# Dense feed-forward gate and up projections: half-step weight units, paired high/low moving operand, and a split PSUM sum on ScalarE and VectorE

A Trainium2 kernel in raw Bass, reviewed for correctness before it was run.

## The reference

~~~python
import jax, jax.numpy as jnp
from jax import lax
import numpy as np
D_MODEL = 1024
BATCH = 1
SEQ = 256
DEPTH = 2
GRID_W = 64
NA_HEADS = 8
NA_HEAD_DIM = 64
NA_WIDTH = NA_HEADS * NA_HEAD_DIM
NA_KH_MAX = 8
NA_KW = 16
FN_GROUPS = 8
FN_GROUP_DIM = 64
FN_WIDTH = FN_GROUPS * FN_GROUP_DIM
LRU_BLOCKS = 8
LRU_BLOCK_DIM = 64
LRU_WIDTH = LRU_BLOCKS * LRU_BLOCK_DIM
LRU_C = 8.0
CONV_W = 4
CONV_PAD_LEFT = 2
N_BRANCH = 3
BRANCH_WIDTH = 512
SPLITS = [NA_WIDTH, 2 * NA_WIDTH, 3 * NA_WIDTH, 3 * NA_WIDTH + FN_WIDTH,
          3 * NA_WIDTH + FN_WIDTH + LRU_WIDTH, 3 * NA_WIDTH + FN_WIDTH + 2 * LRU_WIDTH]
IN_COLS = 3 * NA_WIDTH + FN_WIDTH + 2 * LRU_WIDTH + N_BRANCH * D_MODEL
D_FF = 3 * D_MODEL
N_EXPERTS = 8
TOP_K = 2
D_FF_EXPERT = D_FF // TOP_K
N_DENSE = (DEPTH + 1) // 2
N_MOE = DEPTH // 2
RMS_EPS = 1e-6
kernel_name = 'hybrid_na_fnet_rglru_moe_encoder'
def rms_norm(x, g):
    xf = x.astype(jnp.float32)
    y = xf * lax.rsqrt(jnp.mean(xf * xf, axis=-1, keepdims=True) + RMS_EPS)
    return (y * g.astype(jnp.float32)).astype(x.dtype)
def neighbourhood_attention(q, k, v, rpb, rows):
    b, s, _ = q.shape
    kh = min(NA_KH_MAX, rows)
    def to_grid(t):
        return t.reshape(b, rows, GRID_W, NA_HEADS, NA_HEAD_DIM).transpose(0, 3, 1, 2, 4)
    qg, kg, vg = to_grid(q), to_grid(k), to_grid(v)
    cols = np.arange(GRID_W)
    col_start = np.clip(cols - NA_KW // 2, 0, GRID_W - NA_KW)
    col_idx = col_start[:, None] + np.arange(NA_KW)[None, :]
    col_off = col_idx - cols[:, None] + (NA_KW - 1)
    rpb_c = rpb.astype(jnp.float32)[:, :, col_off]
    scale = NA_HEAD_DIM ** -0.5
    def one_row(r):
        rs = jnp.clip(r - kh // 2, 0, rows - kh)
        k_band = lax.dynamic_slice_in_dim(kg, rs, kh, axis=2)
        v_band = lax.dynamic_slice_in_dim(vg, rs, kh, axis=2)
        q_row = lax.dynamic_index_in_dim(qg, r, axis=2, keepdims=False)
        k_win = k_band[:, :, :, col_idx, :]
        v_win = v_band[:, :, :, col_idx, :]
        row_off = rs + jnp.arange(kh) - r + (NA_KH_MAX - 1)
        bias = jnp.take(rpb_c, row_off, axis=1).transpose(0, 2, 1, 3)
        scores = jnp.einsum('bhcd,bhicjd->bhcij', q_row, k_win,
                            preferred_element_type=jnp.float32) * scale + bias[None]
        p = jax.nn.softmax(scores.reshape(b, NA_HEADS, GRID_W, kh * NA_KW), axis=-1)
        p = p.reshape(scores.shape).astype(v.dtype)
        return jnp.einsum('bhcij,bhicjd->bhcd', p, v_win)
    out = lax.map(one_row, jnp.arange(rows))
    return out.transpose(1, 0, 3, 2, 4).reshape(b, s, NA_WIDTH)
def fourier_mix(u):
    b, s, _ = u.shape
    ug = u.astype(jnp.float32).reshape(b, s, FN_GROUPS, FN_GROUP_DIM)
    f = jnp.fft.fft2(ug, axes=(1, 3), norm='ortho').real
    return f.reshape(b, s, FN_WIDTH).astype(u.dtype)
def centred_depthwise_conv(u, w, bias):
    s = u.shape[1]
    up = jnp.pad(u, ((0, 0), (CONV_PAD_LEFT, CONV_W - 1 - CONV_PAD_LEFT), (0, 0)))
    y = up[:, 0:s] * w[0]
    for t in range(1, CONV_W):
        y = y + up[:, t:t + s] * w[t]
    return y + bias
def block_diag(u, w, bias):
    b, s, _ = u.shape
    ub = u.reshape(b, s, LRU_BLOCKS, LRU_BLOCK_DIM)
    return jnp.einsum('bsnc,ncd->bsnd', ub, w).reshape(b, s, LRU_WIDTH) + bias
def rg_lru_direction(u, wa, ba, wx, bx, lam, reverse):
    s = u.shape[1]
    uf = u.astype(jnp.float32)
    r = jax.nn.sigmoid(block_diag(u, wa, ba).astype(jnp.float32))
    i = jax.nn.sigmoid(block_diag(u, wx, bx).astype(jnp.float32))
    log_a = -LRU_C * r * jax.nn.softplus(-lam.astype(jnp.float32))
    a = jnp.exp(log_a)
    mult = jnp.sqrt(-jnp.expm1(2.0 * log_a))
    first = s - 1 if reverse else 0
    mult = jnp.where((jnp.arange(s) == first)[None, :, None], jnp.ones_like(mult), mult)
    bterm = mult * i * uf
    def combine(c1, c2):
        a1, b1 = c1
        a2, b2 = c2
        return a1 * a2, a2 * b1 + b2
    _, h = lax.associative_scan(combine, (a, bterm), axis=1, reverse=reverse)
    return h
def recurrent_branch(u_x, u_gate, conv_w, conv_b, wa, ba, wx, bx, lam):
    c = centred_depthwise_conv(u_x, conv_w, conv_b)
    h = (rg_lru_direction(c, wa[0], ba[0], wx[0], bx[0], lam[0], False)
         + rg_lru_direction(c, wa[1], ba[1], wx[1], bx[1], lam[1], True))
    return (h * jax.nn.gelu(u_gate.astype(jnp.float32))).astype(u_x.dtype)
def hybrid_mixer(xn, rows, w_in, b_in, rpb, conv_w, conv_b, wa, ba, wx, bx, lam, w_branch, w_out):
    b, s, d = xn.shape
    proj = xn @ w_in + b_in
    q, k, v, u_f, u_x, u_g, gates = jnp.split(proj, SPLITS, axis=-1)
    y_a = neighbourhood_attention(q, k, v, rpb, rows)
    y_b = fourier_mix(u_f)
    y_c = recurrent_branch(u_x, u_g, conv_w, conv_b, wa, ba, wx, bx, lam)
    br = jnp.stack([y_a, y_b, y_c], axis=2)
    y_br = jnp.einsum('bskc,kcd->bskd', br, w_branch)
    g = jax.nn.sigmoid(gates.astype(jnp.float32)).reshape(b, s, N_BRANCH, d)
    merged = jnp.sum(g * y_br.astype(jnp.float32), axis=2).astype(xn.dtype)
    return merged @ w_out
def swiglu(x, w_gu, w_down):
    g, u = jnp.split(x @ w_gu, 2, axis=-1)
    return (jax.nn.silu(g) * u) @ w_down
def moe_swiglu(x, w_router, w_gu, w_down):
    b, s, d = x.shape
    xt = x.reshape(b * s, d)
    logits = (xt @ w_router).astype(jnp.float32)
    top_v, top_i = lax.top_k(logits, TOP_K)
    top_w = jax.nn.softmax(top_v, axis=-1)
    comb = jnp.sum(jax.nn.one_hot(top_i, N_EXPERTS, dtype=jnp.float32) * top_w[..., None], axis=1)
    y = jnp.zeros((b * s, d), jnp.float32)
    for e in range(N_EXPERTS):
        y = y + comb[:, e:e + 1] * swiglu(xt, w_gu[e], w_down[e]).astype(jnp.float32)
    return y.astype(x.dtype).reshape(b, s, d)
def setup_inputs(seed: int = 0) -> dict:
    key = jax.random.key(seed)
    ks = jax.random.split(key, 24)
    f32 = jnp.float32
    def nrm(kk, shape, scale):
        return jax.random.normal(kk, shape, f32) * scale
    a_c = jax.random.uniform(ks[11], (DEPTH, 2, LRU_WIDTH), f32, 0.9, 0.999)
    a_base = a_c ** (1.0 / LRU_C)
    lru_lambda = jnp.log(a_base) - jnp.log1p(-a_base)
    return {
        'x': nrm(ks[0], (BATCH, SEQ, D_MODEL), 1.0),
        'norm_mix_g': 1.0 + nrm(ks[1], (DEPTH, D_MODEL), 0.02),
        'w_in': nrm(ks[2], (DEPTH, D_MODEL, IN_COLS), D_MODEL ** -0.5),
        'b_in': nrm(ks[3], (DEPTH, IN_COLS), 0.02),
        'na_rpb': nrm(ks[4], (DEPTH, NA_HEADS, 2 * NA_KH_MAX - 1, 2 * NA_KW - 1), 0.02),
        'conv_w': nrm(ks[5], (DEPTH, CONV_W, LRU_WIDTH), CONV_W ** -0.5),
        'conv_b': nrm(ks[6], (DEPTH, LRU_WIDTH), 0.02),
        'lru_wa': nrm(ks[7], (DEPTH, 2, LRU_BLOCKS, LRU_BLOCK_DIM, LRU_BLOCK_DIM), LRU_BLOCK_DIM ** -0.5),
        'lru_ba': nrm(ks[8], (DEPTH, 2, LRU_WIDTH), 0.02),
        'lru_wx': nrm(ks[9], (DEPTH, 2, LRU_BLOCKS, LRU_BLOCK_DIM, LRU_BLOCK_DIM), LRU_BLOCK_DIM ** -0.5),
        'lru_bx': nrm(ks[10], (DEPTH, 2, LRU_WIDTH), 0.02),
        'lru_lambda': lru_lambda,
        'w_branch': nrm(ks[12], (DEPTH, N_BRANCH, BRANCH_WIDTH, D_MODEL), BRANCH_WIDTH ** -0.5),
        'w_out': nrm(ks[13], (DEPTH, D_MODEL, D_MODEL), D_MODEL ** -0.5),
        'norm_ffn_g': 1.0 + nrm(ks[14], (DEPTH, D_MODEL), 0.02),
        'ffn_w_gu': nrm(ks[15], (N_DENSE, D_MODEL, 2 * D_FF), D_MODEL ** -0.5),
        'ffn_w_down': nrm(ks[16], (N_DENSE, D_FF, D_MODEL), D_FF ** -0.5),
        'router_w': nrm(ks[17], (N_MOE, D_MODEL, N_EXPERTS), D_MODEL ** -0.5),
        'moe_w_gu': nrm(ks[18], (N_MOE, N_EXPERTS, D_MODEL, 2 * D_FF_EXPERT), D_MODEL ** -0.5),
        'moe_w_down': nrm(ks[19], (N_MOE, N_EXPERTS, D_FF_EXPERT, D_MODEL), D_FF_EXPERT ** -0.5),
        'final_g': 1.0 + nrm(ks[20], (D_MODEL,), 0.02),
    }
def reference(x, norm_mix_g, w_in, b_in, na_rpb, conv_w, conv_b, lru_wa, lru_ba, lru_wx, lru_bx,
              lru_lambda, w_branch, w_out, norm_ffn_g, ffn_w_gu, ffn_w_down, router_w, moe_w_gu,
              moe_w_down, final_g):
    rows = x.shape[1] // GRID_W
    h = x
    for l in range(DEPTH):
        xn = rms_norm(h, norm_mix_g[l])
        h = h + hybrid_mixer(xn, rows, w_in[l], b_in[l], na_rpb[l], conv_w[l], conv_b[l],
                             lru_wa[l], lru_ba[l], lru_wx[l], lru_bx[l], lru_lambda[l],
                             w_branch[l], w_out[l])
        xn = rms_norm(h, norm_ffn_g[l])
        if l % 2 == 0:
            h = h + swiglu(xn, ffn_w_gu[l // 2], ffn_w_down[l // 2])
        else:
            h = h + moe_swiglu(xn, router_w[l // 2], moe_w_gu[l // 2], moe_w_down[l // 2])
    return rms_norm(h, final_g)
_drawn_inputs = setup_inputs
def setup_inputs(seed=0):
    import zlib
    import numpy as np
    out = dict(_drawn_inputs(seed))
    spreads = {}
    factors = {'na_rpb': 14.599, 'lru_ba': 26.001, 'lru_bx': 7.631, 'final_g': 8.692}
    for name, (base, spread) in spreads.items():
        noise = np.random.default_rng([zlib.crc32(name.encode()), seed]).standard_normal(out[name].shape)
        drawn = base * np.exp(spread * noise) if base else spread * noise
        out[name] = __import__('jax').numpy.asarray(drawn.astype(out[name].dtype))
    for name, factor in factors.items():
        out[name] = (out[name] * factor).astype(out[name].dtype)
    return out
~~~

## The kernel before

This version passed the check below.

Parts that the change does not touch are left out, as marked.

~~~python
import math
from contextlib import ExitStack
import numpy as np
import concourse.bass as bass
from concourse import mybir
F32 = mybir.dt.float32
F32R = mybir.dt.float32r
U32 = mybir.dt.uint32
I32 = mybir.dt.int32
ALU = mybir.AluOpType
ACT = mybir.ActivationFunctionType
AX_X = mybir.AxisListType.X
GELU_C = math.sqrt(2 / math.pi)
P = 128
SEQ, D = 256, 1024
TT = SEQ // P
KC = D // P
GRID_W = 64
ROWS = SEQ // GRID_W
HEADS, HD = 8, 64
KH_MAX, KW = 8, 16
BR = 512
BC = BR // P
IN_COLS = 3 * BR + BR + 2 * BR + 3 * D
D_FF = 3 * D
E, FE = 8, D_FF // 2
SCALE = HD ** -0.5
EPS = 1e-6
NEG = -1e30
BT_SLOTS = ROWS + 2
UNIT = 1024
RAW = 6
RAW_MOE = 18
RH = 4
RH_MOE = 6
AHEAD = RH - 1
AHEAD_MOE = RH_MOE - 1
UF, UX, Q, K, V, UG = 3, 4, 0, 1, 2, 5
GROUPS = [UF, UX, Q, K, V, UG] + list(range(6, 12))
GATE0 = 6
U_IN = 4 * len(GROUPS)
BRANCHES = [(dg, k) for dg in range(2) for k in (1, 2, 0)]
U_BR = 2 * len(BRANCHES)
U_OUT = KC
U_MIX = U_IN + U_BR + U_OUT
FF_STEPS = D_FF // 512
U_FF = 12 * FF_STEPS
FE_STEPS = FE // 512
U_EX = 12 * FE_STEPS
BASE_MIX = [0, U_MIX + U_FF]
BASE_FF = U_MIX
BASE_MOE = 2 * U_MIX + U_FF
AT_F1, AT_F2, AT_LF, AT_LB, AT_GELU, AT_ATT = 8, 12, 16, 25, 34, 28
AT_CONV = 9
UNITS_ATT = [(hp, t) for hp in range(HEADS // 2) for t in range(TT)]
NA = len(UNITS_ATT)
C_ID, C_TRI, C_ONE, C_IOTA, C_CC, C_MASK, C_DFT, C_I8, C_TOK = 0, 128, 256, 384, 640, 896, 960, 1472, 1480
C_COLS = 1484
FIRST_SLOTS = P // TT
# ... lines 60 to 85 left out
def build(nc, x, norm_mix_g, w_in, b_in, rpb, conv_w, conv_b, lru_wa, lru_ba, lru_wx, lru_bx,
          lru_lambda, w_branch, w_out, norm_ffn_g, ffn_w_gu, ffn_w_down, router_w, moe_w_gu,
          moe_w_down, final_g, consts, out):
    with ExitStack() as ctx:
        def sb(name, shape, dt=F32):
            return ctx.enter_context(nc.sbuf_tensor(name, shape, dt))
        def sem(name):
            return ctx.enter_context(nc.semaphore(name))
        raw = sb("raw", [P, RAW, UNIT])
        w_hi = sb("w_hi", [P, RH, UNIT], F32R)
        w_lo = sb("w_lo", [P, RH, UNIT], F32R)
        h = sb("h", [P, TT, D])
        xh = sb("xh", [P, KC, SEQ], F32R)
        xl = sb("xl", [P, KC, SEQ], F32R)
        yh = sb("yh", [P, 3 * BC, SEQ], F32R)
        yl = sb("yl", [P, 3 * BC, SEQ], F32R)
        gates = sb("gates", [P, 3 * KC, SEQ])
        gflat = gates[:, :, :].rearrange("p c s -> p (c s)")
        hn = gflat[:, 0:TT * D].rearrange("p (t d) -> p t d", t=TT)
        junk = gflat[:, TT * D:2 * TT * D].rearrange("p (t d) -> p t d", t=TT)
        rows_in = gflat[:, 5 * D:5 * D + 2 * P].rearrange("p (a b) -> p a b", a=2)
        xrow = gflat[:, 2 * D:3 * D]
        xt_full = gflat[:, 4 * D:6 * D]
        xt_3d = xt_full.rearrange("p (c s) -> p c s", c=KC)
        silu_t = gflat[:, 3 * D:4 * D]
        weighted = gflat[:, 5 * D:5 * D + P]
        prod_t = gflat[:, 4 * D:5 * D]
        W = BC * SEQ
        N_BIAS, N_UX = HEADS * BT_SLOTS * GRID_W, BC * (SEQ + 4)
        mix = sb("mix", [P, N_BIAS + 9 * W + N_UX])
        bias_t = mix[:, 0:N_BIAS].rearrange("p (s c) -> p s c", c=GRID_W)
        q_t, k_t, v_t, uf_t, ug_t, conv_t = (mix[:, N_BIAS + W * i:N_BIAS + W * i + W] for i in range(6))
        q_t, k_t, conv_t = (a.rearrange("p (c s) -> p c s", c=BC) for a in (q_t, k_t, conv_t))
        v_t = v_t.rearrange("p (t n) -> p t n", t=TT)
        lru = mix[:, N_BIAS + 6 * W:N_BIAS + 9 * W].rearrange("p (a n) -> p a n", a=3)
        ux_t = mix[:, N_BIAS + 9 * W:N_BIAS + 9 * W + N_UX].rearrange("p (c s) -> p c s", c=BC)
        row = sb("row", [P, D])
        p_t = sb("p_t", [P, 2, 2, SEQ])
# ... lines 124 to 139 left out
        hn_rows = nc.dram_tensor("hn_rows", (SEQ, D), F32, kind="Internal").ap()
# ... lines 141 to 144 left out
        ps = ctx.enter_context(nc.psum_tensor("ps", [P, 8, 512], F32))
# ... lines 146 to 150 left out
        NB = IN_COLS // P
        O_CW = 2 * NB
        O_CB = O_CW + 2 * 4 * BC
        O_BA = O_CB + 2 * BC
        O_BX = O_BA + 4 * BC
        O_LAM = O_BX + 4 * BC
        N_COL = O_LAM + 4 * BC
        O_SP, O_NSP, O_HBA, O_HBX, O_BQ, O_GB = 0, 16, 32, 48, 64, 72
# ... lines 159 to 193 left out
        eps_ok, bias_ok = sem("eps_ok"), sem("bias_ok")
        h_ready, squares, rms_ok, normed = sem("h_ready"), sem("squares"), sem("rms_ok"), sem("normed")
        xt_ps, xh_ok, xl_ok, acc_first = sem("xt_ps"), sem("xh_ok"), sem("xl_ok"), sem("acc_first")
        evac_a, evac_d = sem("evac_a"), sem("evac_d")
        f1_ps, ut_a, ut_d, f2_ps, yb_full, yb_h, yb_l = sem("f1_ps"), sem("ut_a"), sem("ut_d"), sem("f2_ps"), sem("yb_full"), sem("yb_h"), sem("yb_l")
        conv_ok, lru_ps, lru_tanh, lru_dec, mult_in, mult_ok, scanned = (
            sem("conv_ok"), sem("lru_ps"), sem("lru_tanh"), sem("lru_dec"), sem("mult_in"), sem("mult_ok"), sem("scanned"))
        gelu_in, gelu_t, yc_ok, yc_h, yc_l = sem("gelu_in"), sem("gelu_t"), sem("yc_ok"), sem("yc_h"), sem("yc_l")
        s_ps, s_max, p_exp, p_norm, pt_ps, pt_ok, av_ps, ya_h, ya_l = (
            sem("s_ps"), sem("s_max"), sem("p_exp"), sem("p_norm"), sem("pt_ps"), sem("pt_ok"), sem("av_ps"), sem("ya_h"), sem("ya_l"))
        merged, mh_ok, ml_ok = sem("merged"), sem("mh_ok"), sem("ml_ok")
        ft_ps = sem("ft_ps")
        silu_ok, prod_ok, ah_ok, al_ok, at_ps = sem("silu_ok"), sem("prod_ok"), sem("ah_ok"), sem("al_ok"), sem("at_ps")
        xt_a, xt_d, lg_ps, g_first, lg_d, w2_ok, mask_ok, comb_ok, pos_ps, cnt_ps, cnt_ok = (
            sem("xt_a"), sem("xt_d"), sem("lg_ps"), sem("g_first"), sem("lg_d"), sem("w2_ok"), sem("mask_ok"), sem("comb_ok"), sem("pos_ps"),
            sem("cnt_ps"), sem("cnt_ok"))
        gw_ok = sem("gw_ok")
        rows_out, token_ok, row_ps, row_ok, xr_in = sem("rows_out"), sem("token_ok"), sem("row_ps"), sem("row_ok"), sem("xr_in")
        g_ok, gth_ps, xgh_ok, xgl_ok, gt_ps, gt_ok, slot_zero, ysh_ok, ysl_ok, sc_ps, sc_add = (
            sem("g_ok"), sem("gth_ps"), sem("xgh_ok"), sem("xgl_ok"), sem("gt_ps"), sem("gt_ok"), sem("slot_zero"),
            sem("ysh_ok"), sem("ysl_ok"), sem("sc_ps"), sem("sc_add"))
        weighed = sem("weighed")
        half_down, half_sq, half_ok = sem("half_down"), sem("half_sq"), sem("half_ok")
        out_ok, stored = sem("out_ok"), sem("stored")
        dve_link, act_link = sem("dve_link"), sem("act_link")
        ACT_EVACS = [g not in (UF, V) for g in GROUPS] + [False] * len(BRANCHES)
        DVE_EVACS = [g < GATE0 for g in GROUPS] + [True] * len(BRANCHES)
# ... lines 221 to 262 left out
        def _(sp):
            def load(base, k, src, i=0, per=0):
                u = base + k
                ring = RAW_MOE if u >= BASE_MOE else RAW
                dst, arrived, _ = place(u)
                if u >= ring:
                    sp.wait_ge(lo_done, i * per + (u - ring + 1))
                sp.dma_start(dst.rearrange("p (k n) -> p k n", k=src.shape[1]), src).then_inc(arrived, 16)
            def square(w, r, c):
                return w[256 * r:256 * r + 256, 512 * c:512 * c + 512].rearrange("(k p) n -> p k n", p=P)
            def wide(w, r):
                return w[P * r:P * r + P, :].rearrange("(k p) n -> p k n", p=P)
            def load_tables(l, k):
# ... lines 276 to 281 left out
                elif 4 <= k < 4 + HEADS:
                    hd = k - 4
                    for r in range(2):
                        src = bass.AP(rpb.tensor, ((l * HEADS + hd) * (2 * KH_MAX - 1) + KH_MAX - ROWS + 1 - r) * P,
                                      [[1, GRID_W], [P, BT_SLOTS], [1, GRID_W]])
                        sp.dma_start(bias_t[r * GRID_W:(r + 1) * GRID_W, hd * BT_SLOTS:(hd + 1) * BT_SLOTS, :],
                                     src).then_inc(bias_in[hd // 2], 16)
            def load_vectors():
                sp.dma_start(rows_in[0:2 * NB, 0, :], b_in.rearrange("l (j p) -> (l j) p", p=P)).then_inc(vec_in, 16)
                r = 0
                for src, n in ((conv_w.rearrange("l t (m p) -> (l t m) p", p=P), O_CB - O_CW),
# ... lines 293 to 295 left out
                               (lru_lambda.rearrange("l d (m p) -> (l d m) p", p=P), 4 * BC)):
                    sp.dma_start(rows_in[r:r + n, 1, :], src).then_inc(vec_in, 16)
                    r += n
                sp.dma_start(cst[:, P:], consts[:, P:]).then_inc(const_in, 16)
# ... lines 300 to 316 left out
                        load(BASE_MIX[l], k, square(w_branch[l, b], r, dg))
                        k += 1
                for r in range(U_OUT):
                    load(BASE_MIX[l], k, wide(w_out[l], r))
                    k += 1
            def dense():
                gu, down = ffn_w_gu[0], ffn_w_down[0]
                for r in range(4):
                    load(BASE_FF, r, square(gu, r, 0))
                for r in range(4):
                    load(BASE_FF, 4 + r, square(gu, r, FF_STEPS))
                with sp.Fori(0, FF_STEPS - 1) as i:
                    for half in range(2):
                        for r in range(4):
                            c = (i + (1 + half * FF_STEPS)) * 512
                            src = gu[256 * r:256 * r + 256, bass.ds(c, 512)].rearrange("(k p) n -> p k n", p=P)
                            load(BASE_FF + 8, 4 * half + r, src, i, 12)
                    for r in range(4):
                        src = down[bass.ds(i * 512 + r * P, P), :].rearrange("(k p) n -> p k n", p=P)
                        load(BASE_FF + 8, 8 + r, src, i, 12)
                for r in range(4):
                    load(BASE_FF, U_FF - 4 + r, wide(down, 4 * (FF_STEPS - 1) + r))
            def experts(p):
                base = BASE_MOE + p * E * U_EX
                if p == 0:
                    sp.wait_ge(lo_done, BASE_MOE)
                with sp.Fori(0, E) as e:
                    k = 0
                    gu, dn = moe_w_gu[0, e], moe_w_down[0, e]
# ... lines 346 to 369 left out
        def _(pool):
            def load_row(src, offset, read=None, count=0):
                if read is not None:
                    pool.wait_ge(read, count)
                pool.dma_start(row[:, :], bass.AP(src.tensor, offset, [[0, P], [1, D]])).then_inc(row_in, 16)
            def mask_tables(l, hp):
                pool.wait_ge(const_in, 16)
# ... lines 377 to 379 left out
                pool.tensor_tensor(bias_t[:, n * hp:n * hp + n, :], bias_t[:, n * hp:n * hp + n, :], m,
                                   ALU.add).then_inc(bias_ok, 1)
            def mixer(l):
                load_row(b_in, l * IN_COLS + 2 * BR, normed, 2 * TT * (2 * l + 1))
# ... lines 384 to 395 left out
            for e in range(E):
                pool.wait_ge(row_ok, e + 1)
                pool.wait_ge(gth_ps, 2 * e + 2)
                pool.indirect_dma_start(xrow, None, hn_rows, bass.IndirectOffsetOnAxis(slot_row[:, 0:1], 0)).then_inc(xr_in, 16)
        @block.scalar
        def _(act):
            links = [0]
            def link(ins):
                links[0] += 1
                ins.then_inc(act_link, 1)
                act.wait_ge(act_link, links[0])
            def hi(base, k, i=0, per=0):
                u = base + k
                ring = RAW_MOE if u >= BASE_MOE else RAW
                src, arrived, count = place(u)
                act.wait_ge(arrived, 16 * (per // ring) * i + count)
                if u >= RH:
                    act.wait_ge(unit_used, i * per + last_reader(u))
# ... lines 414 to 464 left out
            def mixer(l):
                B = BASE_MIX[l]
# ... lines 467 to 481 left out
                for k in range(U_MIX):
# ... lines 483 to 517 left out
                    if k == AT_F2 + 1:
                        act.wait_ge(yb_full, l + 1)
                        act.activation(yhf[:, D:2 * D], lru[:, 2, :], ACT.Copy).then_inc(yb_h, 1)
                    for d, at in ((0, AT_LF), (1, AT_LB)):
                        if k == at or k == at + 1:
# ... lines 523 to 556 left out
                    if k == AT_GELU + 5:
                        act.wait_ge(yc_ok, l + 1)
                        act.activation(yhf[:, 2 * D:3 * D], lru[:, 1, :], ACT.Copy, scale=0.5).then_inc(yc_h, 1)
                    j = (k - AT_ATT) // 2 if (k - AT_ATT) % 2 == 0 else -1
                    if 2 <= j < NA + 2:
# ... lines 562 to 564 left out
                        act.activation(pt_t[:, :, :].rearrange("p h s -> p (h s)"), ps[:, 7, :],
                                       ACT.Copy).then_inc(pt_ok, 1)
                    if 0 <= j < NA:
                        act.wait_ge(s_max, NA * l + j + 1)
# ... lines 569 to 572 left out
                    if j >= 4 and j % 2 == 0 and j - 3 < NA:
                        hp = (j - 3) // 2
                        act.wait_ge(av_ps, NA * l + j - 2)
                        act.activation(yh[:, hp, :], ps[:, 6, 0:SEQ], ACT.Copy).then_inc(ya_h, 1)
                    for dg in range(2):
                        if k == U_IN + 6 * (dg + 1) + 1:
                            for b in range(2):
                                act.wait_ge(merged, 4 * l + 2 * dg + b + 1)
                                at = 1024 * dg + 512 * b
                                act.activation(xhf[:, at:at + 512], gflat[:, at:at + 512],
                                               ACT.Copy, scale=0.5).then_inc(mh_ok, 1)
                    if RH <= k + AHEAD < U_MIX:
                        hi(B, k + AHEAD)
            def step_hi(n, dst, i=0, per=0):
                for b in range(2):
                    act.wait_ge(prod_ok, 2 * i * per + (2 * n - 1 + b))
                    act.activation(dst[:, 512 * b:512 * b + 512], prod_t[:, 512 * b:512 * b + 512],
                                   ACT.Copy).then_inc(ah_ok, 1)
            def turned_hi():
                for t in range(TT):
                    act.wait_ge(ft_ps, t + 1)
                    act.activation(yh[:, 0:4, P * t:P * t + P], ps[:, 4 + t, :].rearrange("p (c s) -> p c s", c=4),
                                   ACT.Copy).then_inc(ah_ok, 1)
            def dense():
                B = BASE_FF
                enter(1, B)
                def silu(n, g_end, i=0):
                    act.wait_ge(unit_used, i * 12 + g_end)
                    if n > 1:
                        act.wait_ge(prod_ok, 2 * i + 2 * (n - 1))
                    for b in range(2):
                        act.activation(silu_t[:, 512 * b:512 * b + 512], ps[:, b, :], ACT.Silu).then_inc(silu_ok, 1)
                for k in range(RH, 8):
                    hi(B, k)
                silu(1, B + 4)
                for k in range(12):
                    hi(B + 8, k)
                    if k == 3:
                        turned_hi()
                    if k == 7:
                        silu(2, B + 12)
                with act.Fori(0, FF_STEPS - 2) as i:
                    for k in range(12):
                        hi(B + 20, k, i, 12)
                        if k == 2:
                            act.wait_ge(unit_used, i * 12 + (B + 20))
                            step_hi(2, yhf[:, 0:1024], i, 1)
                        if k == 7:
                            silu(3, B + 24, i)
                for k in range(4):
                    hi(B + U_FF - 4, k)
                    if k == 0:
                        step_hi(FF_STEPS, yhf[:, 1024:2048])
            def experts(p):
                B = BASE_MOE + p * E * U_EX
                def silu(e, s):
                    act.wait_ge(unit_used, e * U_EX + (B + (4, 12, 24)[s]))
                    act.wait_ge(prod_ok, e * FE_STEPS + (ff_count(p, 0, s) - 1))
                    act.activation(silu_t[:, 0:512], ps[:, 2 * (s % 2), :], ACT.Silu).then_inc(silu_ok, 1)
                def weighted_g(e):
                    act.wait_ge(g_ok, e + ((E + 1) * p + 1))
# ... lines 634 to 638 left out
                def gather_hi(n, e):
                    for b in range(2):
                        act.wait_ge(gth_ps, e * 2 + (2 * n + b + 1))
                        act.activation(xg_h[:, 512 * b:512 * b + 512], ps[:, 6 + b, :], ACT.Copy).then_inc(xgh_ok, 1)
                def rows_hi(n, e):
                    last = n % (E + 1) == 0
                    if not last:
                        act.wait_ge(unit_used, e * U_EX + B)
                    for b in range(2):
                        if last and b == 0:
                            act.wait_ge(half_down, p + 1)
                        if last and b == 1:
                            act.wait_ge(unit_used, B + E * U_EX)
                        ins = act.activation(ys_h[:, 512 * b:512 * b + 512], ps[:, 4 + b, :], ACT.Copy,
                                             scale=slot_w)
                        ins.then_inc(ysh_ok, 1)
                def product_hi(e, s):
                    act.wait_ge(at_ps, e * FE_STEPS + at_count(p, s))
                    o = 2048 + 512 * (s % 2)
                    act.activation(yhf[:, o:o + 512], ps[:, 2 * (s % 2), :], ACT.Copy).then_inc(ah_ok, 1)
                if p == 0:
                    norm_table(3)
                    for t in range(TT):
# ... lines 662 to 664 left out
                        act.activation(xt_3d[:, 0:4, P * t:P * t + P], ps[:, 4, :].rearrange("p (c s) -> p c s", c=4),
                                       ACT.Copy).then_inc(xt_a, 1)
                    hi(B, 2)
                    link(act.activation(table_in, eps_t[:, 0:1], ACT.Exp))
# ... lines 669 to 680 left out
                act.wait_ge(comb_ok, 1)
                def turn(e, last):
                    rows_hi((E + 1) * p + 1, e)
                    for k in range(AHEAD_MOE, U_EX + AHEAD_MOE):
# ... lines 685 to 694 left out
                        if k == 16 + AHEAD_MOE:
                            act.wait_ge(gt_ps, e + (E * p + 1))
                            act.activation(gt_t[:, :], ps[:, 6, 0:P], ACT.Copy).then_inc(gt_ok, 1)
                            act.activation(weighted, ps[:, 6, P:2 * P], ACT.Copy, accum_out=slot_w).then_inc(gt_ok, 1)
                        if k == 20 + AHEAD_MOE:
                            product_hi(e, 1)
# ... lines 701 to 734 left out
        def _(dve):
# ... lines 736 to 838 left out
            def mixer(l):
                B = BASE_MIX[l]
# ... lines 841 to 854 left out
                for k in range(U_MIX):
# ... lines 856 to 957 left out
                    for d, at in ((0, AT_LF), (1, AT_LB)):
                        t_buf = uf_t[:, :] if d else lru[:, 2, :]
                        if k == at + 5:
# ... lines 961 to 964 left out
                            dve.scalar_tensor_tensor(out=t_3d, in0=ux_in, scalar=1.0, in1=t_3d,
                                                     op0=ALU.add, op1=ALU.mult).then_inc(mult_in, 1)
                        if k == at + 3:
                            dve.wait_ge(lru_tanh, 2 * (2 * l + d + 1))
# ... lines 969 to 978 left out
                        if k == at + 8:
                            if d:
                                dve.tensor_tensor_scan(t_buf[:, ::-1], lru[:, 0, ::-1], lru[:, 1, ::-1], 0.0,
                                                       ALU.mult, ALU.add).then_inc(scanned, 1)
                            else:
                                dve.tensor_tensor_scan(t_buf, lru[:, 0, :], lru[:, 1, :], 0.0,
                                                       ALU.mult, ALU.add).then_inc(scanned, 1)
                    if k == AT_GELU + 0:
                        dve.wait_ge(scanned, 2 * l + 2)
# ... lines 988 to 997 left out
                    if k == AT_GELU + 4:
                        dve.wait_ge(gelu_t, l + 1)
                        dve.scalar_tensor_tensor(out=lru[:, 1, :], in0=lru[:, 0, :], scalar=1.0, in1=lru[:, 2, :],
                                                 op0=ALU.add, op1=ALU.mult).then_inc(yc_ok, 1)
                    if k == AT_GELU + 7:
                        dve.wait_ge(yc_h, l + 1)
# ... lines 1004 to 1007 left out
                    if U_IN < k <= U_IN + U_BR and (k - U_IN) % 2 == 0:
                        dg, br = BRANCHES[nb]
                        n = len(GROUPS) + nb
                        dve.wait_ge(unit_used, group_end(l, n))
                        dve.wait_ge(evac_a, evacs(ACT_EVACS, l, n))
                        for b in range(2):
# ... lines 1014 to 1018 left out
                        if nb % 3 == 2:
# ... lines 1020 to 1025 left out
                            for b in range(2):
                                at = 1024 * dg + 512 * b
                                dve.tensor_tensor(gflat[:, at:at + 512], gflat[:, at:at + 512],
                                                  gflat[:, 2048 + at:2048 + at + 512], ALU.add).then_inc(merged, 1)
                    for dg in range(2):
                        if k == U_IN + 6 * (dg + 1) + 1:
                            for b in range(2):
                                dve.wait_ge(mh_ok, 4 * l + 2 * dg + b + 1)
                                at = 1024 * dg + 512 * b
                                dve.scalar_tensor_tensor(out=xlf[:, at:at + 512], in0=gflat[:, at:at + 512], scalar=0.5,
                                                         in1=xhf[:, at:at + 512].bitcast(F32), op0=ALU.mult,
                                                         op1=ALU.subtract).then_inc(ml_ok, 1)
                    if RH <= k + AHEAD < U_MIX:
                        lo(B, k + AHEAD)
            def product(n, b_u, u_end, i=0, per=0, units=0):
                dve.wait_ge(unit_used, i * units + u_end)
                if n > 1:
                    dve.wait_ge(al_ok, 2 * i * per + 2 * (n - 1))
                for b in range(2):
                    dve.wait_ge(silu_ok, 2 * i * per + (2 * n - 1 + b))
                    dve.tensor_tensor(prod_t[:, 512 * b:512 * b + 512], ps[:, b_u + b, :],
                                      silu_t[:, 512 * b:512 * b + 512], ALU.mult).then_inc(prod_ok, 1)
            def step_lo(n, i=0, per=0, at=0):
                for b in range(2):
                    dst = slice(at + 512 * b, at + 512 * b + 512)
                    dve.wait_ge(ah_ok, 2 * i * per + (2 * n - 1 + b))
                    dve.tensor_tensor(ylf[:, dst], prod_t[:, 512 * b:512 * b + 512], yhf[:, dst].bitcast(F32),
                                      ALU.subtract).then_inc(al_ok, 1)
            def turned_lo():
                for t in range(TT):
                    at = (slice(None), slice(0, 4), slice(P * t, P * t + P))
                    dve.wait_ge(ah_ok, t + 1)
                    dve.tensor_tensor(yl[at], ps[:, 4 + t, :].rearrange("p (c s) -> p c s", c=4), yh[at].bitcast(F32),
                                      ALU.subtract).then_inc(al_ok, 1)
            def dense():
                B = BASE_FF
                enter(1, B)
                for k in range(RH, 8):
                    lo(B, k)
                for k in range(12):
                    lo(B + 8, k)
                    if k == 0:
                        product(1, 2, B + 8)
                    if k == 4:
                        turned_lo()
                with dve.Fori(0, FF_STEPS - 2) as i:
                    for k in range(12):
                        lo(B + 20, k, i, 12)
                        if k == 0:
                            product(2, 2, B + 20, i, 1, 12)
                        if k == 3:
                            step_lo(2, i, 1)
                for k in range(4):
                    lo(B + U_FF - 4, k)
                    if k == 0:
                        product(FF_STEPS, 2, B + U_FF - 8)
                        step_lo(FF_STEPS, at=1024)
            def build_g(p, e):
                for t in range(TT):
                    o = C_IOTA + FIRST_SLOTS * p
                    ins = dve.tensor_scalar(g_t[:, 2 * t, :], cst[:, o:o + FIRST_SLOTS],
                                            pos[:, t, bass.ds(e, 1)], mask[:, t, bass.ds(e, 1)],
                                            ALU.is_equal, ALU.mult)
                ins.then_inc(g_ok, 1)
            def experts(p):
                B = BASE_MOE + p * E * U_EX
                def product_rows(s, e):
                    dve.wait_ge(unit_used, e * U_EX + (B + (8, 16, 28)[s]))
                    dve.wait_ge(silu_ok, e * FE_STEPS + ff_count(p, 0, s))
                    dve.wait_ge(prod_ok, e * FE_STEPS + (ff_count(p, 0, s) - 1))
                    if s or p:
                        dve.wait_ge(at_ps, e * FE_STEPS + (at_count(p, s) - 1))
                    dve.tensor_tensor(prod_t[:, 0:512], ps[:, 2 * (s % 2) + 1, :], silu_t[:, 0:512],
                                      ALU.mult).then_inc(prod_ok, 1)
                def product_lo(s, e):
                    dve.wait_ge(ah_ok, e * FE_STEPS + ff_count(p, 0, s))
                    o = 2048 + 512 * (s % 2)
                    dve.tensor_tensor(ylf[:, o:o + 512], ps[:, 2 * (s % 2), :], yhf[:, o:o + 512].bitcast(F32),
                                      ALU.subtract).then_inc(al_ok, 1)
                def rows_of_slots(e):
                    dve.wait_ge(row_ps, e + 1)
# ... lines 1107 to 1118 left out
                def scatter_add(n, e, qs=range(4)):
                    for q in qs:
                        half, t = q // 2, q % 2
                        dve.wait_ge(sc_ps, e * 4 + (4 * (n - 1) + q + 1))
                        dve.tensor_tensor(h[:, t, 512 * half:512 * half + 512], ps[:, (6, 7, 4, 5)[q], :],
                                          h[:, t, 512 * half:512 * half + 512], ALU.add).then_inc(sc_add, 1)
                if p == 0:
                    dve.memset(small[:, 80:152], 0.0)
# ... lines 1127 to 1152 left out
                if p == 0:
                    lo(B, 3)
                    lo(B, 4)
                    route_weights()
                def turn(e, last):
                    rows_lo((E + 1) * p + 1, e)
                    for k in range(AHEAD_MOE, U_EX + AHEAD_MOE):
# ... lines 1160 to 1191 left out
                dve.wait_ge(half_sq, TT * (p + 1))
                dve.tensor_scalar(rms_bias, ss_half, 1.0 / D, EPS, ALU.mult, ALU.add).then_inc(half_ok, 1)
                scatter_add((E + 1) * (p + 1), 0, range(2, 4))
                dve.wait_ge(sc_add, 4 * (E + 1) * (p + 1))
# ... lines 1196 to 1199 left out
            def top_two(t):
# ... lines 1201 to 1207 left out
                dve.scalar_tensor_tensor(out=mask[:, t, 0:E], in0=number, scalar=idxf[:, t, 0:1], in1=oh2[:, t, :],
                                         op0=ALU.is_equal, op1=ALU.add).then_inc(mask_ok, 1)
            def slot_table(t):
                dve.wait_ge(pos_ps, t + 1)
# ... lines 1212 to 1242 left out
        def _(pe):
            mm = pe.matmul
            def mm3(dst, ah, al, bh, bl, first, last):
                mm(dst, ah, bh, start=first, stop=False, skip_group_check=True)
                mm(dst, ah, bl, start=False, stop=False, skip_group_check=True)
                return mm(dst, al, bh, start=False, stop=last, skip_group_check=True)
            def split(base, k, i=0, per=0):
                u = base + k
                pe.wait_ge(lo_done, i * per + (u + 1))
                return halves(u)
            def unit_columns(base, k, r, banks, xs, width, i=0, per=0, last=None):
                wh, wl = split(base, k, i, per)
                for kk in range(2):
                    for m in range(4):
                        at = width * m
                        dst = ps[:, banks + at // 512, at % 512:at % 512 + width]
                        c = 2 * r + kk
                        o = 512 * kk + P * m
                        ins = mm3(dst, wh[:, o:o + P], wl[:, o:o + P], xs[0][:, width * c:width * c + width],
                                  xs[1][:, width * c:width * c + width],
                                  first=(c == 0 and at % 512 == 0), last=(last == c))
                ins.then_inc(unit_used, 1)
                return ins
            def unit_tokens(base, k, r, banks, i=0, per=0):
                wh, wl = split(base, k, i, per)
                for kk in range(2):
                    for t in range(TT):
                        c = 2 * r + kk
                        ins = mm3(ps[:, banks + t, :], xh[:, c, P * t:P * t + P], xl[:, c, P * t:P * t + P],
                                  wh[:, 512 * kk:512 * kk + 512], wl[:, 512 * kk:512 * kk + 512],
                                  first=(c == 0), last=(c == KC - 1))
                ins.then_inc(unit_used, 1)
            def unit_tokens_tile(base, k, r, bank, t):
                wh, wl = split(base, k)
                for kk in range(2):
                    c = 2 * r + kk
# ... lines 1279 to 1281 left out
                if t == TT - 1:
                    ins.then_inc(unit_used, 1)
            def tile_wide(base, k, a_h, a_l, t, first, last, i=0, per=0, halves=range(2)):
                wh, wl = split(base, k, i, per)
                for half in halves:
# ... lines 1287 to 1289 left out
                return ins
            def unit_wide(base, k, a_h, a_l, tiles, first, last, i=0, per=0):
                for t in range(tiles):
                    ins = tile_wide(base, k, a_h, a_l, t, first, last, i, per)
                ins.then_inc(unit_used, 1)
            def last_wide(base, k, a_h, a_l, n, ready):
                for t in range(TT):
                    for j in range(4):
# ... lines 1298 to 1307 left out
                        if t == 1:
                            ins.then_inc(unit_used, 1)
                        if t == 1 and j == 2:
                            turn(n, 0, 0)
# ... lines 1312 to 1317 left out
            def turn(n, t, b):
# ... lines 1319 to 1322 left out
                ins.then_inc(xt_ps, 1)
            def first_tokens(n, base, bank):
                def split_ready(t, r):
                    if n == 0:
# ... lines 1327 to 1340 left out
            def mixer(l):
                B = BASE_MIX[l]
# ... lines 1343 to 1460 left out
            def dense():
                B = BASE_FF
                first_tokens(1, B, 0)
                for k in range(4, 8):
                    unit_tokens(B, k, k - 4, 2)
                def turn_product():
                    for t in range(TT):
                        pe.wait_ge(prod_ok, t + 1)
                        for m in range(4):
                            ins = pe.transpose(ps[:, 4 + t, P * m:P * m + P], prod_t[:, 512 * t + P * m:512 * t + P * m + P],
                                               ident)
                        ins.then_inc(ft_ps, 1)
                def gate_up(B, n, i=0, per=0):
                    for k in range(8):
                        if k == 0:
                            pe.wait_ge(silu_ok, 2 * i + 2 * (n - 1))
                        if k == 4:
                            pe.wait_ge(prod_ok, 2 * i + 2 * (n - 1))
                        unit_columns(B, k, k % 4, 2 * (k // 4), (xhf, xlf), SEQ, i, per, last=KC - 1)
                        if n == 2 and k == 1:
                            turn_product()
                def down(B, n, first, i=0, per=0):
                    for k in range(4):
                        if k % 2 == 0:
                            pe.wait_ge(al_ok, 2 * i + (2 if n == 1 else 2 * n - 1 + k // 2))
                        unit_wide(B, k, yh[:, k, :], yl[:, k, :], TT, first and k == 0, False, i, per)
                gate_up(B + 8, 2)
                down(B + 16, 1, True)
                with pe.Fori(0, FF_STEPS - 2) as i:
                    gate_up(B + 20, 3, i, 12)
                    down(B + 28, 2, False, i, 12)
# ... lines 1492 to 1534 left out
            def positions(t):
                pe.wait_ge(mask_ok, t + 1)
                mm(ps[:, 3, E * t:E * t + E], tri, mask[:, t, 0:E], start=True, stop=True).then_inc(pos_ps, 1)
            def route():
                pe.wait_ge(rw_in, 16)
# ... lines 1540 to 1558 left out
            def experts(p):
                B = BASE_MOE + p * E * U_EX
# ... lines 1561 to 1651 left out
_INS = ["x", "norm_mix_g", "w_in", "b_in", "na_rpb", "conv_w", "conv_b", "lru_wa", "lru_ba", "lru_wx", "lru_bx",
        "lru_lambda", "w_branch", "w_out", "norm_ffn_g", "ffn_w_gu", "ffn_w_down", "router_w", "moe_w_gu",
        "moe_w_down", "final_g"]
def kernel(**inputs):
# ... lines 1656 to 1664 left out
    for name, a in arrays.items():
        a = np.ascontiguousarray(a)
        feeds[f"in_{name}_dram"] = a
        args.append(nc.dram_tensor(f"in_{name}_dram", a.shape, mybir.dt.from_np(a.dtype), kind="ExternalInput").ap())
    args.append(nc.dram_tensor("out_0_dram", (1, SEQ, D), F32, kind="ExternalOutput").ap())
# ... lines 1670 to 1673 left out
~~~

## The change

The change cuts TensorE work in the dense SwiGLU layer. `xh` and `xl` become two planes of one tensor `xx`, so one 512-column matmul of the high weight half covers both planes, and a 256-column matmul adds the low weight half times `xh`. Each bank then holds the main term in its first half and the correction terms in its second half; ScalarE copies out the second half and VectorE adds the first. Weights for steps 2 to 6 arrive as 512-row by 256-column units, so gate and up of each half step finish early and the product is formed during the same twelve units.

~~~diff
--- before.py
+++ after.py
@@ -94,10 +94,10 @@
         raw = sb("raw", [P, RAW, UNIT])
         w_hi = sb("w_hi", [P, RH, UNIT], F32R)
         w_lo = sb("w_lo", [P, RH, UNIT], F32R)
         h = sb("h", [P, TT, D])
-        xh = sb("xh", [P, KC, SEQ], F32R)
-        xl = sb("xl", [P, KC, SEQ], F32R)
+        xx = sb("xx", [P, 2, KC, SEQ], F32R)
+        xh, xl = xx[:, 0, :, :], xx[:, 1, :, :]
         yh = sb("yh", [P, 3 * BC, SEQ], F32R)
         yl = sb("yl", [P, 3 * BC, SEQ], F32R)
         gates = sb("gates", [P, 3 * KC, SEQ])
         gflat = gates[:, :, :].rearrange("p c s -> p (c s)")
@@ -107,8 +107,10 @@
         xrow = gflat[:, 2 * D:3 * D]
         xt_full = gflat[:, 4 * D:6 * D]
         xt_3d = xt_full.rearrange("p (c s) -> p c s", c=KC)
         silu_t = gflat[:, 3 * D:4 * D]
+        gate_sb = gflat[:, 5 * D:5 * D + 512].rearrange("p (m s) -> p m s", m=2)
+        up_sb = gflat[:, 5 * D + 512:6 * D].rearrange("p (m s) -> p m s", m=2)
         weighted = gflat[:, 5 * D:5 * D + P]
         prod_t = gflat[:, 4 * D:5 * D]
         W = BC * SEQ
         N_BIAS, N_UX = HEADS * BT_SLOTS * GRID_W, BC * (SEQ + 4)
@@ -202,8 +204,9 @@
         s_ps, s_max, p_exp, p_norm, pt_ps, pt_ok, av_ps, ya_h, ya_l = (
             sem("s_ps"), sem("s_max"), sem("p_exp"), sem("p_norm"), sem("pt_ps"), sem("pt_ok"), sem("av_ps"), sem("ya_h"), sem("ya_l"))
         merged, mh_ok, ml_ok = sem("merged"), sem("mh_ok"), sem("ml_ok")
         ft_ps = sem("ft_ps")
+        gate_low, gate_sum, up_low, up_sum = sem("gate_low"), sem("gate_sum"), sem("up_low"), sem("up_sum")
         silu_ok, prod_ok, ah_ok, al_ok, at_ps = sem("silu_ok"), sem("prod_ok"), sem("ah_ok"), sem("al_ok"), sem("at_ps")
         xt_a, xt_d, lg_ps, g_first, lg_d, w2_ok, mask_ok, comb_ok, pos_ps, cnt_ps, cnt_ok = (
             sem("xt_a"), sem("xt_d"), sem("lg_ps"), sem("g_first"), sem("lg_d"), sem("w2_ok"), sem("mask_ok"), sem("comb_ok"), sem("pos_ps"),
             sem("cnt_ps"), sem("cnt_ok"))
@@ -325,13 +328,13 @@
                     load(BASE_FF, r, square(gu, r, 0))
                 for r in range(4):
                     load(BASE_FF, 4 + r, square(gu, r, FF_STEPS))
                 with sp.Fori(0, FF_STEPS - 1) as i:
-                    for half in range(2):
-                        for r in range(4):
-                            c = (i + (1 + half * FF_STEPS)) * 512
-                            src = gu[256 * r:256 * r + 256, bass.ds(c, 512)].rearrange("(k p) n -> p k n", p=P)
-                            load(BASE_FF + 8, 4 * half + r, src, i, 12)
+                    for k in range(8):
+                        half, part, r = k // 4, k // 2 % 2, k % 2
+                        c = (i + (1 + part * FF_STEPS)) * 512 + 256 * half
+                        src = gu[512 * r:512 * r + 512, bass.ds(c, 256)].rearrange("(k p) n -> p k n", p=P)
+                        load(BASE_FF + 8, k, src, i, 12)
                     for r in range(4):
                         src = down[bass.ds(i * 512 + r * P, P), :].rearrange("(k p) n -> p k n", p=P)
                         load(BASE_FF + 8, 8 + r, src, i, 12)
                 for r in range(4):
@@ -595,31 +598,46 @@
                                    ACT.Copy).then_inc(ah_ok, 1)
             def dense():
                 B = BASE_FF
                 enter(1, B)
-                def silu(n, g_end, i=0):
-                    act.wait_ge(unit_used, i * 12 + g_end)
-                    if n > 1:
-                        act.wait_ge(prod_ok, 2 * i + 2 * (n - 1))
+                def silu(n, g_end):
+                    act.wait_ge(unit_used, g_end)
                     for b in range(2):
                         act.activation(silu_t[:, 512 * b:512 * b + 512], ps[:, b, :], ACT.Silu).then_inc(silu_ok, 1)
+                def gate_copy(n, half, end, i=0):
+                    act.wait_ge(unit_used, i * 12 + end)
+                    act.activation(gate_sb, ps[:, 0:2, SEQ:2 * SEQ], ACT.Copy).then_inc(gate_low, 1)
+                def gate_silu(n, half, i=0):
+                    act.wait_ge(gate_sum, 2 * i + (2 * (n - 2) + half + 1))
+                    act.wait_ge(prod_ok, 2 * i + (2 * (n - 2) + half + 1))
+                    act.activation(silu_t[:, 512 * half:512 * half + 512].rearrange("p (m s) -> p m s", m=2), gate_sb,
+                                   ACT.Silu).then_inc(silu_ok, 1)
+                def up_copy(n, half, end, i=0):
+                    act.wait_ge(unit_used, i * 12 + end)
+                    act.wait_ge(prod_ok, 2 * i + (2 * (n - 1) + half))
+                    act.activation(up_sb, ps[:, 2:4, SEQ:2 * SEQ], ACT.Copy).then_inc(up_low, 1)
+                def column_step(n, k, end, i=0):
+                    if k in (5, 9):
+                        gate_copy(n, k // 9, end + (2, 6)[k // 9], i)
+                    if k in (6, 10):
+                        gate_silu(n, k // 10, i)
+                    if k in (7, 11):
+                        up_copy(n, k // 11, end + (4, 8)[k // 11], i)
                 for k in range(RH, 8):
                     hi(B, k)
                 silu(1, B + 4)
                 for k in range(12):
                     hi(B + 8, k)
                     if k == 3:
                         turned_hi()
-                    if k == 7:
-                        silu(2, B + 12)
+                    column_step(2, k, B + 8)
                 with act.Fori(0, FF_STEPS - 2) as i:
                     for k in range(12):
                         hi(B + 20, k, i, 12)
                         if k == 2:
                             act.wait_ge(unit_used, i * 12 + (B + 20))
                             step_hi(2, yhf[:, 0:1024], i, 1)
-                        if k == 7:
-                            silu(3, B + 24, i)
+                        column_step(3, k, B + 20, i)
                 for k in range(4):
                     hi(B + U_FF - 4, k)
                     if k == 0:
                         step_hi(FF_STEPS, yhf[:, 1024:2048])
@@ -1036,14 +1054,29 @@
                                                          in1=xhf[:, at:at + 512].bitcast(F32), op0=ALU.mult,
                                                          op1=ALU.subtract).then_inc(ml_ok, 1)
                     if RH <= k + AHEAD < U_MIX:
                         lo(B, k + AHEAD)
-            def product(n, b_u, u_end, i=0, per=0, units=0):
-                dve.wait_ge(unit_used, i * units + u_end)
-                if n > 1:
-                    dve.wait_ge(al_ok, 2 * i * per + 2 * (n - 1))
+            def gate_add(n, half, i=0):
+                dve.wait_ge(gate_low, 2 * i + (2 * (n - 2) + half + 1))
+                dve.tensor_tensor(gate_sb, ps[:, 0:2, 0:SEQ], gate_sb, ALU.add).then_inc(gate_sum, 1)
+            def half_product(n, half, i=0):
+                dve.wait_ge(up_low, 2 * i + (2 * (n - 2) + half + 1))
+                dve.tensor_tensor(up_sb, ps[:, 2:4, 0:SEQ], up_sb, ALU.add).then_inc(up_sum, 1)
+                dve.wait_ge(up_sum, 2 * i + (2 * (n - 2) + half + 1))
+                dve.wait_ge(silu_ok, 2 * i + (2 * (n - 1) + half + 1))
+                dve.wait_ge(al_ok, 2 * i + 2 * (n - 1))
+                at = slice(512 * half, 512 * half + 512)
+                dve.tensor_tensor(prod_t[:, at].rearrange("p (m s) -> p m s", m=2), up_sb,
+                                  silu_t[:, at].rearrange("p (m s) -> p m s", m=2), ALU.mult).then_inc(prod_ok, 1)
+            def column_step(n, k, i=0):
+                if k in (5, 9):
+                    gate_add(n, k // 9, i)
+                if k in (7, 11):
+                    half_product(n, k // 11, i)
+            def product(b_u, u_end):
+                dve.wait_ge(unit_used, u_end)
                 for b in range(2):
-                    dve.wait_ge(silu_ok, 2 * i * per + (2 * n - 1 + b))
+                    dve.wait_ge(silu_ok, 1 + b)
                     dve.tensor_tensor(prod_t[:, 512 * b:512 * b + 512], ps[:, b_u + b, :],
                                       silu_t[:, 512 * b:512 * b + 512], ALU.mult).then_inc(prod_ok, 1)
             def step_lo(n, i=0, per=0, at=0):
                 for b in range(2):
@@ -1064,22 +1097,21 @@
                     lo(B, k)
                 for k in range(12):
                     lo(B + 8, k)
                     if k == 0:
-                        product(1, 2, B + 8)
+                        product(2, B + 8)
                     if k == 4:
                         turned_lo()
+                    column_step(2, k)
                 with dve.Fori(0, FF_STEPS - 2) as i:
                     for k in range(12):
                         lo(B + 20, k, i, 12)
-                        if k == 0:
-                            product(2, 2, B + 20, i, 1, 12)
                         if k == 3:
                             step_lo(2, i, 1)
+                        column_step(3, k, i)
                 for k in range(4):
                     lo(B + U_FF - 4, k)
                     if k == 0:
-                        product(FF_STEPS, 2, B + U_FF - 8)
                         step_lo(FF_STEPS, at=1024)
             def build_g(p, e):
                 for t in range(TT):
                     o = C_IOTA + FIRST_SLOTS * p
@@ -1262,8 +1294,19 @@
                                   xs[1][:, width * c:width * c + width],
                                   first=(c == 0 and at % 512 == 0), last=(last == c))
                 ins.then_inc(unit_used, 1)
                 return ins
+            def unit_pair(base, k, r, banks, i=0, per=0):
+                wh, wl = split(base, k, i, per)
+                for kk in range(4):
+                    for m in range(2):
+                        c = 4 * r + kk
+                        o = 256 * kk + P * m
+                        mm(ps[:, banks + m, :].rearrange("p (a s) -> p a s", a=2), wh[:, o:o + P], xx[:, :, c, :],
+                           start=(c == 0), stop=False, skip_group_check=True)
+                        ins = mm(ps[:, banks + m, SEQ:2 * SEQ], wl[:, o:o + P], xh[:, c, :],
+                                 start=False, stop=(c == KC - 1), skip_group_check=True)
+                ins.then_inc(unit_used, 1)
             def unit_tokens(base, k, r, banks, i=0, per=0):
                 wh, wl = split(base, k, i, per)
                 for kk in range(2):
                     for t in range(TT):
@@ -1471,13 +1514,14 @@
                                                ident)
                         ins.then_inc(ft_ps, 1)
                 def gate_up(B, n, i=0, per=0):
                     for k in range(8):
-                        if k == 0:
-                            pe.wait_ge(silu_ok, 2 * i + 2 * (n - 1))
-                        if k == 4:
-                            pe.wait_ge(prod_ok, 2 * i + 2 * (n - 1))
-                        unit_columns(B, k, k % 4, 2 * (k // 4), (xhf, xlf), SEQ, i, per, last=KC - 1)
+                        half, part, r = k // 4, k // 2 % 2, k % 2
+                        if r == 0 and n == 2 and half == 0:
+                            pe.wait_ge((silu_ok, prod_ok)[part], 2)
+                        elif r == 0:
+                            pe.wait_ge((gate_sum, up_sum)[part], 2 * i + (2 * (n - 2) + half))
+                        unit_pair(B, k, r, 2 * part, i, per)
                         if n == 2 and k == 1:
                             turn_product()
                 def down(B, n, first, i=0, per=0):
                     for k in range(4):
~~~

## The check

The check is the build for the chip, then a run in the instruction-level simulator with its race detector on. The run must end, and the outputs must be finite and agree with the reference within bounds. The ways it can end:

A. it passes
B. a data race: two accesses to the same memory (SBUF, PSUM or DRAM) that nothing orders, a PSUM bank conflict among them
C. a semaphore race: a wait that different increments can meet, or an increment or clear that is not ordered with a wait and can change what the wait sees
D. deadlock or hang: instructions wait on each other for ever, whether the build finds the cycle, the simulator stops, or the run times out
E. NaN or inf turns up in an output or on the way
F. wrong values: finite, but they differ from the reference by more than the check allows
G. a read of memory that was never written or still holds another tile's data, or an access out of bounds
H. the build refuses the kernel: no space, an operand or instruction that the hardware rules do not allow, or a check of the builder such as low-precision accumulation
I. the chip stops the program with an error

## The review, before the run

**Indices and layout.** A unit holds `gu[512*r:512*r+512, ds(c, 256)]` as `[P, 4, 256]`. `unit_pair` reads `o = 256*kk + P*m` with `c = 4*r + kk`, so contraction chunks 0 to 7 match. Load order `half = k//4, part = k//2 % 2, r = k % 2` is the same in `gate_up`. Chunk `2*half + m` lands in `prod_t` at 256 columns each, as `down` expects in `yh[:, k, :]`.

**PSUM bits.** `start=(c == 0)` sits on the 512-wide matmul. It clears the bank and writes all 512 columns, so the 256-wide matmul accumulates on set bits. The halves hold wh·xh and wh·xl + wl·xh, the same three terms as `mm3`. The first half never gets `stop=True`, but both calls pass `skip_group_check=True`, and the stop flag does nothing on the hardware (Trainium skill, PSUM page).

**Bank reuse.**
- Banks 0 and 1: `gate_copy` waits `unit_used` E+2 or E+6, then signals `gate_low`. `gate_add` waits for that and signals `gate_sum`, and PE waits for it at k=0 and k=4. In the loop these waits are 2i+2 and 2i+3, against two increments before the loop and two per trip.
- Banks 2 and 3: the same chain with `up_low` and `up_sum`.
- The first half step waits for `(silu_ok, prod_ok)[part]` at 2, which covers the reads of step 1.
- ACT and DVE never read one bank together.

**Totals seen by later code.** `silu_ok` is 2 + 2 + 4·2 = 12 and `prod_ok` is 2 + 2 + 8 = 12. Both match the old totals, so the expert counts still hold.

**SBUF reuse.**
- `silu_t` half: `gate_silu` waits `prod_ok` at 2i+3+half, the product that last read it.
- `up_sb`: `up_copy` waits `prod_ok` at 2i+4+half. VectorE's read after its own write waits on `up_sum`.
- `prod_t`: `half_product` waits `al_ok` at 2i+4, after `step_lo` at k=3 of the same trip.
- `gate_sb` and `up_sb` lie in `gflat[:, 5*D:6*D]`. The mixer reads that region before `merged`; vectors and experts use it outside the dense phase.

**Deadlock.** Assuming `last_reader` frees a slot four units later, `hi(B+13)` needs `unit_used` B+10, exactly what `gate_copy` at k=5 wants. PE unit B+12 needs `gate_sum` 1, which DVE gives at k=5 after `lo(B+13)`. Unit B+14 needs `up_sum` 1, which comes at k=7 after `hi(B+15)`, which needs only B+12. `up_copy` at k=11 needs `prod_ok` 3, made at DVE k=7. In the loop, ACT at k=2 waits for `prod_ok` 2i+4, made in the previous block. No cycle.

**Build.** `xh` and `xl` are now access patterns rather than tensors. Other views such as `lru` are indexed the same way. Moving shape `[P, 2, 256]` matches the output view, N is 512, and there are four more semaphores and no new SBUF.

**Least trusted place.** `gate_copy` for half 1 overwrites `gate_sb`, which `gate_silu` for half 0 read three units earlier on the same engine. No semaphore orders the two: `unit_used` E+6 implies `gate_sum` of half 0, not `silu_ok` of half 0. This is a write after a read on ScalarE, a strict FIFO, with `up_copy` and three `hi` conversions between. The documented same-engine hazard is a read after a write (Trainium skill, VectorE page), which the code does guard with `up_sum`. A detector that ignores program order for every conflict would report it. Across steps the reuse is closed, since `step_hi` waits on `prod_ok`, which implies `silu_ok`.

**Numerics.** Only the order of fp32 sums changes.

Chances: A 66%, B 19%, C 2%, D 4%, E 1%, F 3%, G 1%, H 3%, I 1%.

Forecast: A

## The result

The version failed with a data race.

~~~text
RaceCondition: Single-core race (core 0)
WRITE(gates) without proper synchronization with prior op READ(gates) which is Activation instruction #226, but this WRITE is only synchronized with Activation instructions through #224.
Prior Instruction I-1700 : ACT Activation wait:S[prod_ok]>=1 out=[dt.float32@gates_set+3072:[[6144, 128], [1, 512]]] in=[dt.float32@gates_set+5120:[[6144, 128], [1, 512]], 0, 1, 0] func=ActivationFunctionType.Silu  update:S[silu_ok]++1
Current Instruction I-1714 : ACT Activation wait:S[unit_used]>=82 out=[dt.float32@gates_set+5120:[[6144, 128], [1, 512]]] in=[dt.float32@ps_set+256:[[4096, 128], [512, 2], [1, 256]], 0, 1, 0] func=ActivationFunctionType.Copy  update:S[gate_low]++1
~~~

## The repair

A later version passed the same check. Against the failing version:

~~~diff
--- before.py
+++ after.py
@@ -599,18 +599,19 @@
             def dense():
                 B = BASE_FF
                 enter(1, B)
                 def silu(n, g_end):
                     act.wait_ge(unit_used, g_end)
                     for b in range(2):
                         act.activation(silu_t[:, 512 * b:512 * b + 512], ps[:, b, :], ACT.Silu).then_inc(silu_ok, 1)
                 def gate_copy(n, half, end, i=0):
                     act.wait_ge(unit_used, i * 12 + end)
+                    act.wait_ge(silu_ok, 2 * i + (2 * (n - 1) + half))
                     act.activation(gate_sb, ps[:, 0:2, SEQ:2 * SEQ], ACT.Copy).then_inc(gate_low, 1)
                 def gate_silu(n, half, i=0):
                     act.wait_ge(gate_sum, 2 * i + (2 * (n - 2) + half + 1))
                     act.wait_ge(prod_ok, 2 * i + (2 * (n - 2) + half + 1))
                     act.activation(silu_t[:, 512 * half:512 * half + 512].rearrange("p (m s) -> p m s", m=2), gate_sb,
                                    ACT.Silu).then_inc(silu_ok, 1)
                 def up_copy(n, half, end, i=0):
                     act.wait_ge(unit_used, i * 12 + end)
                     act.wait_ge(prod_ok, 2 * i + (2 * (n - 1) + half))
~~~

## Why

**The fault.** `gate_sb` is one 512-column buffer, `gflat[:, 5*D:5*D + 512]`, shared by both halves of every step from step 2 on. On ScalarE, `gate_silu` reads it and the next half's `gate_copy` overwrites it. `gate_copy` waits only on `act.wait_ge(unit_used, i * 12 + end)`, and nothing behind that wait says that the earlier `gate_silu` has finished.

**Matching the message.** `BASE_FF` is U_MIX = 48 + 12 + 8 = 68. The call before the loop passes `end` = B + 8 = 76. At k=9 `column_step` adds 6, giving `unit_used>=82`, so I-1714 is `gate_copy` for n=2, half 1. Its output at gates+5120 is 5·D, and its input at ps+256 is the second half of banks 0 and 1. I-1700 waits `prod_ok>=1`, reads gates+5120 and writes gates+3072 (`silu_t`), so it is `gate_silu` for n=2, half 0.

**What 82 proves.** Reaching 82 means PE has finished unit B+13, which is k=5 of `gate_up`. At k=4 PE waited for `gate_sum` 1. `gate_add` signals that after `gate_low` 1, which comes from `gate_copy` of half 0. The chain therefore reaches that copy and stops.

ScalarE's order after it is `hi(B+14)` at k=6, then `gate_silu`. If `hi` issues one activation, these three are #224, #225 and #226, which agrees with "only synchronized with Activation instructions through #224". The body of `hi` is partly left out, so this count is a fit, not a proof.

The Silu signals `silu_ok`, whose first waiter is `half_product` on VectorE. That yields `prod_ok` 3. ScalarE first waits for `prod_ok` 3 in `up_copy` at k=11, two units after the overwrite. The wait in `up_copy` at k=7 is for `prod_ok` 2, which dates from step 1.

**The repair.** The added line is `act.wait_ge(silu_ok, 2 * i + (2 * (n - 1) + half))`.

- Step 1 leaves `silu_ok` at 2. For n=2, half 1 the wait is 3, which is exactly the increment of the Silu in the message.
- In trip i of the loop, half 1 waits for 2i+5, the increment of that trip's half 0 Silu. By the code the same gap was there, but the run stopped before showing it.
- For half 0 the wait adds no order that is missing. For n=2 it waits for 2, step 1's Silus, which do not read `gate_sb`. In the loop it waits for 2i+4, which `step_hi` at k=2 already implies through `prod_ok` 2i+4.

The wait removes the race by ordering, because `silu_ok` is attached to the reading instruction itself. It does more than quiet the report. It cannot deadlock, since the awaited increment always comes from an earlier ScalarE instruction.

The weight layout, `xx`, `unit_pair`, the load order and the PE waits on `gate_sum` and `up_sum` needed no repair: the later version passed with all of them unchanged.

**Not settled.** No run splits the repair into its half 0 and half 1 parts. A second `gate_sb` per half would be another way to give the overwrite distance. It is not needed, and no run of it is shown.

## On a chip

Harm on a chip is unlikely but not excluded. The Trainium skill (PSUM page) says that ScalarE's queue is strict FIFO, and the code puts three `hi` conversions and an `up_copy` between the read and the overwrite; the stale data it reports as measured between instructions of one engine comes from reads after writes. No chip run of this pattern is shown.

## The review in hindsight

The review found the exact place and the exact gap: "`unit_used` E+6 implies `gate_sum` of half 0, not `silu_ok` of half 0". It named the cause and then chose A.

The step that went wrong was to rest the forecast on a sentence that is true in itself: "This is a write after a read on ScalarE, a strict FIFO, with `up_copy` and three `hi` conversions between." The forecast took it as likely that the detector accepts program order on one engine for a write after a read, although the review itself named a detector that would not. The FIFO argument concerns the chip, while the check is a detector that counts semaphores.

The code held evidence the other way. In the passing version, `product` has `dve.wait_ge(al_ok, 2 * i * per + 2 * (n - 1))` before it writes `prod_t`. From the loop's second trip on, the awaited `al_ok` is raised by VectorE's own `step_lo`, which reads `prod_t`. That is a wait by one engine on its own earlier reads before it overwrites them. The review quoted the surviving form of this wait in `half_product` as a safety, but did not ask why the matching wait was missing in `gate_copy`.

Nothing shown contradicts the rest. The closing of reuse across steps through `step_hi`, and the totals of 12 for `silu_ok` and `prod_ok`, follow from the code.

## What to carry to other kernels

When a change makes one scratch buffer serve two halves of a step, list every reader of the first half, the writing engine's own included, and trace which semaphore value each reader raises back to the next write. In this check a write after a read on ScalarE needed that chain; program order and intervening instructions did not count. A cross-engine wait says nothing of an instruction issued after the one its chain reaches: here it reached the earlier copy and not the Silu issued after it.
